# A change to a kernel

A Trainium2 kernel in raw Bass. Each change is traced through the code before it is run; then its result is given, and at the end why.

## The inputs

From the reference program:

~~~python
D_MODEL = 1024
BATCH = 1
SEQ = 1024
DEPTH = 1
DEC_BATCH = 8
DEC_SEQ = 4
PAST_LEN = 1024
PAGE_SIZE = 128
PLE_DIM = 256
GROUP_W = D_MODEL // 4
CONV_W = 3
POOL_WINDOWS = (2, 4, 8, 16)
POOL_GW = GROUP_W // len(POOL_WINDOWS)
POOL_BUF = max(POOL_WINDOWS) - 1
DSA_HEADS = 4
DSA_HD = GROUP_W // DSA_HEADS
IDX_HEADS = 8
IDX_HD = 64
IDX_SCALE = IDX_HEADS ** -0.5 * IDX_HD ** -0.5
TOPK_MAX = 256
DIFF_HEADS = 4
DIFF_VD = GROUP_W // DIFF_HEADS
DIFF_QD = DIFF_VD // 2
D_FF = 2816
Q_BLOCK = 128
EPS = 1e-6
SPLIT_SIZES = (GROUP_W, GROUP_W, GROUP_W,
               GROUP_W,
               DSA_HEADS * DSA_HD, DSA_HD, DSA_HD,
               IDX_HEADS * IDX_HD, IDX_HEADS, IDX_HD,
               DIFF_HEADS * 2 * DIFF_QD, DIFF_HEADS * 2 * DIFF_QD, DIFF_HEADS * DIFF_VD)
D_IN = sum(SPLIT_SIZES)
kernel_name = 'hymba_style_hybrid_decode_step'
~~~

The reference program's inputs, by name, type and shape:

~~~text
x_prompt: float32 [1, 1024, 1024]
x_sample: float32 [8, 4, 1024]
state_conv_a: float32 [1, 8, 2, 256]
state_pool: float32 [1, 8, 15, 256]
state_ffn: float32 [1, 8, 2, 2816]
cache_c_k: float32 [80, 1, 128, 64]
cache_c_v: float32 [80, 1, 128, 64]
cache_c_idx: float32 [80, 1, 128, 64]
cache_d_k: float32 [80, 1, 128, 4, 64]
cache_d_v: float32 [80, 1, 128, 4, 64]
page_table: int32 [8, 8]
p_prompt: float32 [1, 1, 1024, 256]
p_sample: float32 [1, 8, 4, 256]
norm_mix: float32 [1, 1024]
w_in: float32 [1, 1024, 2760]
conv_a: float32 [1, 3, 256]
pool_maps: float32 [1, 4, 64, 64]
pool_scale: float32 [1, 256]
diff_lambda: float32 [1, 4, 32]
diff_subln: float32 [1, 64]
w_out: float32 [1, 1024, 1024]
norm_ffn: float32 [1, 1024]
w_gate: float32 [1, 1024, 2816]
w_up: float32 [1, 1024, 2816]
conv_ffn: float32 [1, 3, 2816]
w_down: float32 [1, 2816, 1024]
norm_ple: float32 [1, 1024]
w_ple_gate: float32 [1, 1024, 1024]
w_ple: float32 [1, 256, 1024]
norm_final: float32 [1024]
~~~

## The kernel

This version passes the check below. Parts that the changes do not touch are left out, as marked.

~~~python
import math
from contextlib import ExitStack
import numpy as np
import concourse.bass as bass
from concourse import mybir
P = 128
D = 1024
KC = D // P
SEQ, DB, DT = 1024, 8, 4
NS = DB * DT
NT = SEQ + NS
QT = SEQ // P
# ... lines 13 to 28 left out
NA = TA * P
NB = NT - NA
NBP = SEQ - NA
CB = NB // 2
TC = NT // 3
PROJ = ([(name, c) for c in range(2) for name in ("gc", "gh", "gb")] + [("ka", 0)] + [("qi", j) for j in range(4)]
        + [("cv", 0), ("dv", 0), ("dv", 1), ("pv", 0), ("pv", 1), ("dk", 0), ("dk", 1), ("dq", 0), ("dq", 1), ("cq", 0), ("cq", 1)])
NZ = len(PROJ)
# ... lines 37 to 43 left out
TILES = list(range(TA, QT))
# ... lines 45 to 50 left out
W_OUT = NZ
W_FF = W_OUT + KC
W_PLE = W_FF + 3 * FC
W_PG = W_PLE + 2
W_DA = W_PG + KC
# ... lines 56 to 61 stand in the diff
OUTS = {"y": (KC, P, NT), "st_mix": (P, 2, 1 + DB, 17), "st_ffn": (P, FC, 1 + DB, 2), "c_k": (HD, NT), "c_v": (HD, NT),
        "c_idx": (HD, NT), "d_k": (2, P, NT), "d_v": (2, P, NT)}
def layout(pieces):
    at, out = 0, {}
# ... lines 66 to 74 left out
PARAM, PARAM_N = layout([("g_mix", KC), ("g_ffn", KC), ("g_ple", KC), ("g_final", KC), ("conv_a", 6),
                         ("pool_scale", 2), ("conv_ffn", FC * 3), ("subln", 1)])
def ff_block(kind, f, half=0):
    g = f // 2
# ... lines 79 to 85 stand in the diff
    QUANTA += [("pb", b, c, 24, len(ORDER) - 1) for c in range(2)]
# ... lines 87 to 93 stand in the diff
        SKIPPED.append(len(ORDER) - 1)
    QUANTA.append((kind, f, 0, KC if f < FSPLIT else 3 * KC, len(ORDER) - 1))
def add_down(g, part):
    if g < QUADS:
        ORDER.append(W_DA + 4 * g + part)
        SKIPPED.append(len(ORDER) - 1)
        QUANTA.extend(("d", g, 2 * part + m, 4, len(ORDER) - 1) for m in range(2))
    else:
        ORDER.append(ff_block("d", FSPLIT + 2 * (g - QUADS), part))
        QUANTA.extend(("d", g, 4 * part + m, 6, len(ORDER) - 1) for m in range(4))
def down_of(f):
    return f // 4 if f < FSPLIT else QUADS + (f - FSPLIT) // 2
def add_downs(f):
    if f == FSPLIT - 1 or 4 <= f < FSPLIT:
        add_down(f // 4 - 1, f % 4)
    elif f >= FSPLIT + 2:
        add_down(down_of(f) - 1, f % 2)
    elif f >= FSPLIT:
# ... lines 112 to 124 left out
Q_OF = {q[:3]: n for n, q in enumerate(QUANTA)}
NQ = len(QUANTA)
NFIRST = len(ORDER)
LAST_Q = {q[4]: n for n, q in enumerate(QUANTA)}
FIRST_Q = {q[4]: n for n, q in reversed(list(enumerate(QUANTA)))}
# ... lines 130 to 137 left out
diff_pairs_left = list(range(DB // 2))
# ... lines 139 to 144 left out
pairs_left = list(range(DB // 2))
# ... lines 146 to 155 left out
NU_A = 4
# ... lines 157 to 179 left out
MM = [(n, j) for n, q in enumerate(QUANTA) for j in range(q[3]) if q[0] != "pa"]
LENGTH = [CB if QUANTA[n][0] == "pb" else 4 * NA if QUANTA[n][4] in SKIPPED else NA for n, _ in MM]
N_PB, N_OUT = 2 * NZ * 24, KC * 24
# ... lines 183 to 200 left out
for n in range(NZ):
# ... lines 202 to 209 left out
for n in range(NZ, NQ):
    kind, f, c = QUANTA[n][:3]
# ... lines 212 to 217 left out
        at = put(FREE_AT, min(DONE[gate] + 1, limit(gate + 2)), gate)
        at = put(CONV_AT, min(at + 1, last), f)
        at = put(TANH_AT, min(at + 1, last), f)
        tanh_at = at
        at = put(MUL_AT, min(max(at, DONE[n] + 1), last), f)
# ... lines 223 to 226 left out
for s in range(NZ + 2, NFIRST):
    if s in SKIPPED:
        continue
    first = limit(FIRST_Q[s])
    at = put(HI_AT, min(DONE[LAST_Q[s - 3]] + 2, first), s)
    put(LO_AT, min(at + 1, first), s)
X_HI_AT = START[Q_OF["u", FSPLIT - 1, 0]]
FIRST_SPLIT = QUANTA[Q_OF["g", FSPLIT, 0]][4]
# ... lines 235 to 239 left out
A_STAGES = ["sign"] + list(range(15)) + ["ties"] + list(range(15, BITS)) + ["mask"]
B_STAGES = ([("sign", j) for j in range(NTOP)] + list(range(15)) + [("ties", 0), ("ties", 1)] + list(range(15, BITS))
            + ["found"] + [(what, j) for j in (NTOP - 1, 0) for what in ("need", "mask")])
def stage_places(stages, first, last, places):
    slots = [(n, p) for n in range(first, last) for p in places]
    weights = [{"sign": 4, "ties": 8, "mask": 6, "found": 2}.get(s[0] if type(s) is tuple else s, 4) for s in stages]
# ... lines 246 to 286 left out
def chunks(n):
    kind, i, h = ITEMS[n]
    return {"none": 0, "sdiff": 2, "sdsa": 1}.get(kind, 1 if i < 4 else 2 if i < 6 else 3)
# ... lines 290 to 295 left out
for n in range(NN):
# ... lines 297 to 301 left out
    USES += MISC_AT.get(n, [])
# ... lines 303 to 310 left out
    return use[0] in ("so", "y", "wcol", "dsum") or use[0] == "tr" and use[2] == 1
# ... lines 312 to 314 left out
def build(nc, d):
# ... lines 316 to 318 left out
    with ExitStack() as ctx:
        def sb(name, shape, dt=f32):
            return ctx.enter_context(nc.sbuf_tensor(name, shape, dt))
        def sem(name):
            return ctx.enter_context(nc.semaphore(name))
        AT_H = 0
        AT_XA = AT_H + KC * NT
        AT_XB = AT_XA + 2 * KC * NA
        AT_Z = AT_XB + 2 * KC * NB
# ... lines 328 to 333 left out
        def at(name, shape, word, dt=f32):
            n = 1
            for a in shape[1:]:
                n *= a
            assert word + n <= MEM
            return nc.alloc_sbuf_tensor_at(name, shape, dt, offset=base + 4 * word)
        H = at("H", [P, KC, NT], AT_H)
# ... lines 341 to 347 stand in the diff
        wl = at("wl", [P, 3, KC, P], AT_W, f32r)
        wh = at("wh", [P, 3, KC, P], AT_W + 3 * KC * P, f32r)
        TN_a, TN_b = at("TN_a", [P, 3, NA], AT_TN), at("TN_b", [P, 3, NB], AT_TN)
# ... lines 351 to 356 left out
        SC = at("SC", [P, SC_N], AT_XB)
        PT_b = at("PT_b", [P, 2, SEQ], AT_XB + SC_N)
        gu_a, gu_rest_a = at("gu_a", [P, 6, NA], AT_XB + SC_N + 2 * SEQ), at("gu_rest_a", [P, 2, NA], AT_Z + (GH + 1) * NT)
        gs_a, gs_rest_a = at("gs_a", [P, 6, NA], AT_XB + SC_N + 2 * SEQ, f32r), at("gs_rest_a", [P, 2, NA], AT_Z + (GH + 1) * NT, f32r)
        kring = at("kring", [P, 4, NPG, PAGE], AT_XB + SC_N)
        JUNK = AT_XB + SC_N + 2 * SEQ + 6 * NA
# ... lines 363 to 389 left out
        Y_out_a, Y_out_b = at("Y_out_a", [P, KC, NA], AT_XA), at("Y_out_b", [P, KC, NB], AT_XB)
# ... lines 391 to 407 left out
        stats = sb("stats", [P, 20])
        diag_s = sb("diag_s", [NS, NS])
        eps = sb("eps", [P, 1])
        neghalf = sb("neghalf", [P, QT])
        subln = sb("subln", [P, 1])
        ps8 = ctx.enter_context(nc.psum_tensor("ps", [P, 8, 512], f32))
# ... lines 414 to 427 left out
        def flat(u, rows=slice(0, P)):
            return ps8[rows, 2 * (u % 2):2 * (u % 2) + 2].rearrange("p a b -> p (a b)")
        samples = lambda a: a[:, SEQ:NT].rearrange("p (b t) -> p b t", t=DT)
        part_a, part_b = slice(0, NA), slice(NA, NT)
        class Chain:
# ... lines 433 to 446 left out
                self.n += 1
                ins.then_inc(self.sem, 1)
                return self.n
# ... lines 450 to 457 stand in the diff
        w_raw = [sem(f"w_raw{s}") for s in range(3)]
        w_hi, w_lo = sem("w_hi_split"), sem("w_lo_split")
        dense_mm = sem("dense_products")
        w_used = sem("w_used")
        evac = sem("evacuated")
        def split_hi(act, slot, load_no):
            act.wait_ge(w_raw[slot], 16 * load_no)
            nc.scalar.activation(wh[:, slot], wr[:, slot], ACT.Copy).then_inc(w_hi, 1)
        def hi_of(act, s):
            split_hi(act, s % 3, s // 3 + 1)
        def split_lo(dve, s, slot):
            dve.wait_ge(w_hi, split_no(s) + 1)
            nc.vector.tensor_tensor(wl[:, slot], wr[:, slot], wh[:, slot].bitcast(f32), ALU.subtract).then_inc(w_lo, 1)
        def lo_of(dve, s):
            split_lo(dve, s, s % 3)
        def load_block(sp, block, slot):
            src = d["weights"][block] if type(block) is int else d["weights"][bass.ds(block, 1)].rearrange("o p k m -> p (o k) m")
            sp.dma_start(wr[:, slot], src).then_inc(w_raw[slot], 16)
        def three(t, w_at, x_at, k):
            return ((wh, wl, wh)[t])[:, w_at, k], (x_at[0], x_at[0], x_at[1])[t]
        class Norm:
            def __init__(self, signals, turn, src, gain, rows, sums, factors, split=None, out=None):
                self.turn, self.signals = turn, signals
                self.src, self.gain, self.rows, self.sums, self.factors = src, p_(gain), rows, sums, factors
                self.split, self.out = split, out
                self.width = factors.shape[-1]
                self.full, self.rest = self.width // P, self.width % P
                self.sq, self.sum, self.stat, self.std, self.diag, self.bcast, self.xn, self.hi, self.lo, self.rec = signals
            def until(self, eng, signal, value):
                unsplit = KC * (self.signals is first_norms and self.turn > 1 and signal in (self.hi, self.lo))
                each = {self.sq: KC, self.sum: KC - 1, self.xn: KC, self.hi: KC, self.lo: KC}.get(signal, 1)
                eng.wait_ge(signal, self.turn * each + value - unsplit)
            def tiles(self):
                return [(t, P if t < self.full else self.rest) for t in range(self.full + (self.rest > 0))]
            def square(self, act, k):
# ... lines 493 to 506 stand in the diff
                    self.until(dve, self.sum, k - 1)
                nc.vector.tensor_tensor(self.rows[0], self.rows[0], self.rows[1 + k % 2], ALU.add).then_inc(self.sum, 1)
            def pe_sums(self, pe):
                self.until(pe, self.sum, KC - 1)
# ... lines 511 to 513 left out
            def act_stat(self, act):
                self.until(act, self.stat, 1)
                last = nc.scalar.activation(stats[:, 0:self.full], self.sums[:, 0:self.full], ACT.Identity, bias=eps[:, :], scale=1.0 / D)
                if self.rest:
                    last = nc.scalar.activation(stats[0:NS, QT:QT + 1], self.sums[0:NS, self.full:self.full + 1], ACT.Identity,
                                                bias=eps[0:NS, :], scale=1.0 / D)
                last.then_inc(self.std, 1)
            def pool(self, pool):
                self.until(pool, self.std, 1)
                last = nc.gpsimd.tensor_tensor(stats[:, 10:10 + self.full], stats[:, 0:self.full], neghalf[:, 0:self.full], ALU.pow)
                if self.rest:
                    last = nc.gpsimd.tensor_tensor(stats[0:NS, 10 + QT:11 + QT], stats[0:NS, QT:QT + 1], neghalf[0:NS, 0:1], ALU.pow)
                last.then_inc(self.rec, 1)
            def dve_diag(self, dve):
                self.until(dve, self.rec, 1)
                n = self.full
                last = nc.vector.tensor_tensor(self.rows[0][:, 0:n * P].rearrange("p (t c) -> p t c", c=P),
                                               c_("ident").unsqueeze(1).to_broadcast([P, n, P]),
                                               stats[:, 10:10 + n].unsqueeze(2).to_broadcast([P, n, P]), ALU.mult)
                if self.rest:
                    last = nc.vector.tensor_scalar(diag_s[:, :], c_("ident", NS)[:, 0:NS], stats[0:NS, 10 + QT:11 + QT], None, ALU.mult)
                last.then_inc(self.diag, 1)
            def pe_bcast(self, pe):
                self.until(pe, self.diag, 1)
                for t, w in self.tiles():
                    rhs = self.rows[0][:, t * P:(t + 1) * P] if t < self.full else diag_s[:, :]
                    last = nc.tensor.matmul(self.factors[:, t * P:t * P + w], ones[0:w, :], rhs, start=True, stop=True)
                last.then_inc(self.bcast, 1)
            def dve_scale(self, dve, k):
                if k == 0:
                    self.until(dve, self.bcast, 1)
                if k >= 2 and not self.out:
                    self.until(dve, self.lo, k - 1)
                nc.vector.scalar_tensor_tensor(self.out[k] if self.out else self.rows[1 + k % 2], self.src(k), self.gain[:, k:k + 1], self.factors,
                                               ALU.mult, ALU.mult).then_inc(self.xn, 1)
            def act_hi(self, act, k):
                self.until(act, self.xn, k + 1)
                nc.scalar.activation(self.split[0][:, k], self.rows[1 + k % 2], ACT.Copy).then_inc(self.hi, 1)
            def dve_lo(self, dve, k):
                self.until(dve, self.hi, k + 1)
                nc.vector.tensor_tensor(self.split[1][:, k], self.rows[1 + k % 2], self.split[0][:, k].bitcast(f32),
                                        ALU.subtract).then_inc(self.lo, 1)
            def dve_split(self, dve, first, last):
                for k in range(first, last):
                    self.dve_scale(dve, k)
                    if k:
                        self.dve_lo(dve, k - 1)
                if last == KC:
                    self.dve_lo(dve, KC - 1)
        def norm_signals(name):
            return [sem(f"{name}_{what}") for what in ("squares", "sums", "stat", "std", "diag", "bcast", "scaled", "hi", "lo", "rec")]
# ... lines 565 to 567 left out
        norm_a = Norm(first_norms, 0, lambda k: H[:, k, part_a], "g_mix", tn(TN_a), bank(0), bank(1)[:, 0:NA], (xh_a, xl_a))
        norm_b = Norm(second_norms, 0, lambda k: H[:, k, part_b], "g_mix", [Z[:, QI + r, part_b] for r in range(3)], bank(2),
                      two(4, 2)[:, 0:NB], (xh_b, xl_b))
        norm_ffn_a = Norm(first_norms, 1, lambda k: H[:, k, part_a], "g_ffn", tn(TN_a), bank(7), bank(5)[:, 0:NA], (xh_a, xl_a))
        norm_ffn_b = Norm(second_norms, 1, lambda k: H[:, k, part_b], "g_ffn", tn(TN_b), bank(2), two(6, 2)[:, 0:NB], (xh_b, xl_b))
        norm_ple_a = Norm(first_norms, 2, lambda k: H[:, k, part_a], "g_ple", tn(TR_a), bank(3), bank(3)[:, 0:NA], (xh_a, xl_a))
# ... lines 574 to 601 left out
        def maps_of(n):
            return {"none": 0, "dsa": 1}.get(ITEMS[n][0], 2)
# ... lines 604 to 624 left out
        def split_no(s):
            return s - sum(a < s for a in SKIPPED) if type(s) is int else s - len(SKIPPED)
# ... lines 627 to 634 left out
        def freed(n):
            kind, f, c = QUANTA[n][:3]
            return {"pa": (evac, f + 1), "pb": (evac, NZ + 2 * f + c + 1), "out": (h_out_a, f + 1), "g": (ag_cp, f + 1),
                    "u": (a_mul, f + 1), "d": (h_ffn_a, KC * f + c + 1)}[kind]
        def dense_bank(n):
            return bank({2: 3, 3: 2}.get(n, 6 + n % 2))
        def pe_quantum(pe, n, j):
            kind, f, c, count, s = QUANTA[n]
            out = dense_bank(n)
            if j == 0:
                if s in SKIPPED:
# ... lines 646 to 653 stand in the diff
                    pe.wait_ge(a_mul, 4 * f + count)
                elif kind == "d":
                    pe.wait_ge(ag_lo, 2 * (f - QUADS) + 2)
            k, t = j // 3, j % 3
            if (kind, f) == ("out", 0) and t == 0:
                pe.wait_ge(y_lo_a, k + 1)
            if (kind, f) == ("g", 0):
                norm_ffn_a.until(pe, norm_ffn_a.xn, j + 1)
            if (kind, f) == ("g", FSPLIT) and t == 0:
                pe.wait_ge(xs_lo, k + 1)
            if kind == "d" and f >= QUADS:
                cols = slice(0, NA)
                chunk_no = FSPLIT + 2 * (f - QUADS) + k
                w, x = three(t, s % 3, (gate_up_split(chunk_no, True), gate_up_split(chunk_no, False)), 4 * k + c % 4)
            elif kind in ("g", "u") and f >= FSPLIT:
                cols = slice(0, NA)
                w, x = three(t, s % 3, (xl_a[:, k], xh_a[:, k]), k)
            elif kind == "d":
                cols = slice(0, NA)
                rows = 8 // count
                w, x = wr[:, s % 3, rows * j + c % rows], gate_up_a(4 * f + j)
# ... lines 675 to 704 stand in the diff
            for a in issue(place):
                pe_quantum(pe, *MM[a])
        def z_of(name, j):
            return {"gc": (Z, GC), "gh": (Z, GH), "gb": (H, GB), "qi": (Z, QI), "cv": (Z, CV), "dv": (Z, DV), "pv": (H, PV),
                    "dk": (Z, DK), "dq": (H, DQ), "cq": (H, CQ)}[name], j
        def act_evacuate(act, n):
            kind, f, c, count, s = QUANTA[n]
            act.wait_ge(dense_mm, n + 1)
            name, j = PROJ[f]
            cols, w = (part_a, NA) if kind == "pa" else (slice(NA + c * CB, NA + (c + 1) * CB), CB)
            src = bank(6 + n % 2)[:, 0:w]
            if n == RAW:
                act.wait_ge(evac, RAW)
            if name in ("cv", "dv"):
                act.wait_ge(conv_done, 2 if kind == "pa" else 4)
            if name == "ka":
                for half in range(2):
                    r = slice(HD * half, HD * half + HD)
                    nc.scalar.activation(Z[r, KC2, cols], src[0:HD], ACT.Copy)
                    last = nc.scalar.activation(Z[r, KI2, cols], src[HD:P], ACT.Copy)
            else:
                (where, slot), j = z_of(name, j)
# ... lines 727 to 751 stand in the diff
                if kind == "pb":
                    act_evacuate(act, n)
                if kind == "g":
                    act.wait_ge(dense_mm, n + 1)
                    if f >= 2:
                        act.wait_ge(a_mul, f - 1)
                    nc.scalar.activation(ge_a[:, f % 2, 2:2 + NA], bank(6 + n % 2)[:, 0:NA], ACT.Copy).then_inc(ag_cp, 1)
        def act_dense(act, place):
            for f in TANH_AT.get(place, ()):
# ... lines 761 to 764 left out
            for f in GU_HI_AT.get(place, ()):
                act.wait_ge(a_mul, f + 1)
                nc.scalar.activation(gate_up_split(f, True), gate_up_a(f), ACT.Copy).then_inc(ag_hi, 1)
            for s in HI_AT.get(place, ()):
                if s == FIRST_SPLIT:
                    act.wait_ge(pv_mm, real(SDIFF[-1]) + 1)
                hi_of(act, s)
            if place == X_HI_AT:
                act.wait_ge(tr_mm, TR_OF["sot", SDIFF[-1]] + 1)
                norm_ffn_a.until(act, norm_ffn_a.xn, KC)
                for k in range(KC):
                    nc.scalar.activation(xl_a[:, k], x_a[:, k], ACT.Copy).then_inc(xs_hi, 1)
        row_scale = Z[:, KC2, NA:2 * NA]
        def dve_evacuate(dve, n):
            where, slot = z_of(*PROJ[n])[0]
            dve.wait_ge(dense_mm, n + 1)
# ... lines 781 to 808 stand in the diff
                if kind == "out":
                    if f == 0:
                        dve.wait_ge(x_again_a, 16 * KC)
                    dve.wait_ge(dense_mm, n + 1)
# ... lines 813 to 818 left out
            for f in MUL_AT.get(place, ()):
# ... lines 820 to 833 left out
        def dve_dense(dve, link, place):
            for f in CONV_AT.get(place, ()):
                dve_gate_conv(dve, link, f)
            for f in MUL_AT.get(place, ()):
                if not MUL_FIRST[f]:
                    dve_gate_mul(dve, link, f)
            for f in GU_LO_AT.get(place, ()):
                dve.wait_ge(ag_hi, f - FSPLIT + 1)
                nc.vector.tensor_tensor(gate_up_split(f, False), gate_up_a(f), gate_up_split(f, True).bitcast(f32), ALU.subtract).then_inc(ag_lo, 1)
            for s in LO_AT.get(place, ()):
                lo_of(dve, s)
            if place == X_LO_AT:
                dve.wait_ge(dense_mm, Q_OF["u", FSPLIT - 1, 0] + 1)
                for k in range(KC):
                    dve.wait_ge(xs_hi, k + 1)
                    nc.vector.tensor_tensor(xh_a[:, k], x_a[:, k], xl_a[:, k].bitcast(f32), ALU.subtract).then_inc(xs_lo, 1)
# ... lines 850 to 873 left out
        def dve_conv(dve, link, c, second):
            cols, w = (part_b, NBP) if second else (part_a, NA)
            first = cols.start
            dve.wait_ge(evac, NZ + 2 * PROJ.index(("gb", c)) + 2 if second else PROJ.index(("gb", c)) + 1)
            n = 2 + w + (DB * 6 if second else 0)
            off = 0 if second else 3 * NA
            buf = at_scratch(off, 2 * n)
            U, T = buf[:, 0:n], buf[:, n:2 * n]
            k = p_("conv_a")[:, 3 * c:3 * c + 3]
            tok = lambda a: samples(a)
            if second:
                Us, Ts = (a[:, 2 + w:n].rearrange("p (b t) -> p b t", t=6) for a in (U, T))
                dve.wait_ge(s_early, 16)
                nc.vector.tensor_copy(U[:, 0:2], utail[:, c])
                nc.vector.tensor_copy(Us[:, :, 0:2], early_("st_conv").rearrange("p (c b t) -> p c b t", c=2, t=2)[:, c])
                nc.vector.tensor_tensor(Us[:, :, 2:6], tok(Z[:, GC + c]), tok(Z[:, GH + c]), ALU.mult)
            else:
                nc.vector.memset(U[:, 0:2], 0.0)
            link(nc.vector.tensor_tensor(U[:, 2:2 + w], Z[:, GC + c, first:first + w], Z[:, GH + c, first:first + w], ALU.mult))
            if not second:
                nc.vector.tensor_copy(utail[:, c], U[:, w:w + 2])
            link(nc.vector.tensor_scalar(T[:, 0:n - 2], U[:, 0:n - 2], k[:, 0:1], None, ALU.mult))
            link(nc.vector.scalar_tensor_tensor(T[:, 0:n - 2], U[:, 1:n - 1], k[:, 1:2], T[:, 0:n - 2], ALU.mult, ALU.add))
            link(nc.vector.scalar_tensor_tensor(T[:, 0:n - 2], U[:, 2:n], k[:, 2:3], T[:, 0:n - 2], ALU.mult, ALU.add))
            if second:
                nc.vector.tensor_tensor(tok(H[:, GB + c]), tok(H[:, GB + c]), Ts[:, :, 0:DT], ALU.mult)
                nc.vector.tensor_copy(ST[:, c, 0, 0:2], U[:, w:w + 2])
                nc.vector.tensor_copy(ST[:, c, 1:1 + DB, 0:2], Us[:, :, 4:6])
            nc.vector.tensor_tensor(H[:, GB + c, first:first + w], H[:, GB + c, first:first + w], T[:, 0:w], ALU.mult).then_inc(conv_done, 1)
            dve.wait_ge(conv_done, 2 * second + c + 1)
        def at_scratch(off, n):
            return scratch[:, off:off + n]
        def dve_pool(dve, link, c, second):
            cols, w = (part_b, NBP) if second else (part_a, NA)
            first = cols.start
            dve.wait_ge(evac, NZ + 2 * PROJ.index(("pv", c)) + 2 if second else PROJ.index(("pv", c)) + 1)
# ... lines 910 to 926 left out
            def double(dst, src, step):
                link(nc.vector.tensor_tensor(dst[:, 0:n - 2 * step + 1], src[:, 0:n - 2 * step + 1],
                                             src[:, step:n - step + 1], ALU.add))
            def finish(half, sums, win):
                r = slice(HD * half, HD * half + HD)
                inv = c_("inv_w")[r, c:c + 1]
                off = 16 - win
                if not second:
                    table = c_("inv_cnt")[r, 16 * c:16 * c + 16]
                    link(nc.vector.tensor_tensor(small[r, 0:16], sums[r, off:off + 16], table, ALU.mult))
                    link(nc.vector.tensor_tensor(small[r, 0:16], small[r, 0:16], x[r, 0:16], ALU.subtract))
                last = nc.vector.scalar_tensor_tensor(x[r], sums[r, off:off + w], inv, x[r], ALU.mult, ALU.subtract)
# ... lines 939 to 961 left out
        def pe_misc(pe, use):
            pe_use(pe, use)
            kind = use[0]
            if kind == "v":
                t = use[1]
                w, cols = (P, slice(t * P, t * P + P)) if t < QT else (NS, slice(SEQ, NT))
                pe.wait_ge(evac, NZ if t < TA else NZ + 2 * PROJ.index(("dv", 1)) + 2)
                for j, slot in enumerate((DV, DV + 1, CV)):
                    last = nc.tensor.transpose(use_at(use)[0:w, j * P:(j + 1) * P], Z[:, slot, cols], c_("ident"))
            if kind == "maps":
# ... lines 972 to 974 left out
                cols = part_a if half == 0 else slice(NA + (half - 1) * CB, NA + half * CB)
# ... lines 976 to 985 left out
        def act_misc(act, use):
# ... lines 987 to 993 left out
            if kind == "maps":
                c, half = use[1:]
                cols = part_a if half == 0 else slice(NA + (half - 1) * CB, NA + half * CB)
# ... lines 997 to 1002 left out
        def idx_cols(u):
            i, a, w, p = UNITS[u]
            src = relu_a if u < NU_A else relu_b
            dst = SC_a[:, a:a + w] if u < NU_A else SC[:, SC_AT[i] + a:SC_AT[i] + a + w]
            return src[:, u % 2, :, 0:w], dst
        def pe_idx_unit(pe, u):
            i, a, w, p = UNITS[u]
            if u == 0:
                pe.wait_ge(evac, NZ)
            if u == NU_A:
                pe.wait_ge(evac, 3 * NZ)
# ... lines 1014 to 1020 left out
        def act_idx_unit(act, u):
# ... lines 1022 to 1028 left out
            nc.scalar.activation(idx_cols(u)[0], ps8[:, b:b + 2, 0:w], ACT.Relu, scale=IDX_SCALE).then_inc(idx_relu, 1)
# ... lines 1030 to 1055 left out
        def act_idx_samples(act):
            act.wait_ge(evac, NZ + 2 * PROJ.index(("qi", 3)) + 2)
# ... lines 1058 to 1464 left out
        def act_sample_back(act, n):
            i = ITEMS[n][1]
            act.wait_ge(tr_mm, TR_OF["sot", n] + 1)
            nc.scalar.activation(so[:, 2 * i:2 * i + 2].rearrange("p b (c r) -> p c b r", c=2),
                                 use_at(("sot", n))[:, 0:128].rearrange("p (c b r) -> p c b r", c=2, b=2), ACT.Copy).then_inc(use_cp, 1)
# ... lines 1470 to 1478 left out
        def act_transposed(act, n, c):
# ... lines 1480 to 1485 left out
            pt, src = probs_t(n), use_at(("tr", n, c))
# ... lines 1487 to 1512 left out
        def act_mix_a(act):
# ... lines 1514 to 1517 left out
            for k in range(KC):
                nc.scalar.activation(xh_a[:, k], H[:, k, part_a], ACT.Copy).then_inc(y_hi_a, 1)
        def dve_mix_a(dve):
            for k in range(KC):
                dve.wait_ge(y_hi_a, k + 1)
                nc.vector.tensor_tensor(xl_a[:, k], H[:, k, part_a], xh_a[:, k].bitcast(f32), ALU.subtract).then_inc(y_lo_a, 1)
# ... lines 1524 to 1562 left out
        def dve_maxima(dve, link, n):
# ... lines 1564 to 1571 left out
            for m in range(maps_of(n)):
                u = unit(n, m)
                dve.wait_ge(qk_mm, u + 1)
                src, top = flat(u), mx[:, c + m:c + m + 1]
# ... lines 1576 to 1728 left out
        def pool_mixers(pool, place):
# ... lines 1730 to 1736 left out
            for name, src, block_name, j in STORES:
                if place == pos_after(block_name, j) + 1:
                    pool.wait_ge(evac, NZ + 2 * PROJ.index((block_name, j)) + 2)
                    pool.dma_start(d[name][j] if name[0] == "d" else d[name], src).then_inc(outs_stored, 16)
# ... lines 1741 to 1766 left out
        def idx_page(eng, b, g):
            if b < 2 and g == 0:
                eng.wait_ge(pt_in, 16)
                eng.wait_ge(dense_mm, 3 * NZ)
# ... lines 1771 to 1805 left out
        def sp_second_part(sp):
# ... lines 1807 to 1809 left out
            for place in range(NPOS):
                if place == 0:
                    sp.wait_ge(dense_mm, NZ)
# ... lines 1813 to 1843 left out
        def product_b(pe, first_bank, slot, ready=None):
            order = [(k, c) for k in range(KC) for c in range(2)] if ready else [(k, c) for c in range(2) for k in range(KC)]
            for k, c in order:
                if ready and c == 0:
                    ready(k)
                cols = slice(c * CB, (c + 1) * CB)
# ... lines 1850 to 1853 left out
        def act_mix_b(act):
            act.wait_ge(dy, 2)
            act.wait_ge(use_cp, len(USES))
            for k in range(KC):
                if k == 2:
                    hi_of(act, OB)
                nc.scalar.activation(xh_b[:, k], H[:, k, part_b], ACT.Copy).then_inc(y_hi_b, 1)
            hi_of(act, OB + 1)
        def dve_mix_b(dve):
            for k in range(KC):
# ... lines 1864 to 1867 left out
                nc.vector.tensor_tensor(xl_b[:, k], H[:, k, part_b], xh_b[:, k].bitcast(f32), ALU.subtract).then_inc(y_lo_b, 1)
# ... lines 1869 to 1899 left out
        def act_out(act):
            for m in range(KC):
# ... lines 1902 to 1913 left out
                if m == 4:
                    act.wait_ge(pa_in, 32)
                    for k in range(2):
                        nc.scalar.activation(ph_a[:, k], praw_a[:, k], ACT.Copy).then_inc(p_hi, 1)
# ... lines 1918 to 1933 left out
        def act_ple_a(act, m):
            act.wait_ge(ple_mm, m + 1)
            nc.scalar.activation(PP_a[:, m], bank(4 + m % 2)[:, 0:NA], ACT.Copy).then_inc(ple_cp, 1)
        def two_chunks(a):
            return a.rearrange("p (c t) -> p c t", c=2)
        def dve_out(dve):
            for m in range(KC):
# ... lines 1941 to 1951 left out
                if m == 5:
                    for k in range(2):
                        dve.wait_ge(p_hi, k + 1)
                        nc.vector.tensor_tensor(pl_a[:, k], praw_a[:, k], ph_a[:, k].bitcast(f32), ALU.subtract).then_inc(p_lo, 1)
# ... lines 1956 to 1998 left out
        def pe_down(pe, g, s):
# ... lines 2000 to 2002 left out
            for m in range(KC):
# ... lines 2004 to 2006 left out
                for c in range(2):
# ... lines 2008 to 2010 left out
                    for q in range(2):
                        cols = slice(c * CB, (c + 1) * CB)
# ... lines 2013 to 2017 left out
        def act_gate_up(act, g, s):
            for q in range(2):
# ... lines 2020 to 2027 left out
                nc.scalar.activation(e[:, 2 + NBP:].rearrange("p (b t) -> p b t", t=6)[:, :, 2:6],
                                     bank(1)[:, REST:CB].rearrange("p (b t) -> p b t", t=DT), ACT.Copy).then_inc(g_cp, 1)
# ... lines 2030 to 2039 left out
                nc.scalar.activation(ah_b[:, s % 2, q], gu_b[:, q], ACT.Copy).then_inc(b_hi, 1)
# ... lines 2041 to 2077 left out
        def dve_rest(dve, g, q, s):
            dve.wait_ge(b_hi, 2 * g + q + 1)
            nc.vector.tensor_tensor(al_b[:, s % 2, q], gu_b[:, q], ah_b[:, s % 2, q].bitcast(f32), ALU.subtract).then_inc(b_lo, 1)
        def dve_down(dve, g, s):
            for m in range(KC):
# ... lines 2083 to 2086 left out
                for c in range(2):
# ... lines 2088 to 2091 left out
                    cols = H[:, m, NA + c * CB:NA + (c + 1) * CB]
                    nc.vector.tensor_tensor(cols, cols, down_bank(v), ALU.add).then_inc(h_ffn, 1)
# ... lines 2094 to 2174 left out
        def pe_ple_b(pe):
            pe.wait_ge(p_lo, 4)
            norm_ple_b.until(pe, norm_ple_b.std, 1)
            for m in range(KC):
# ... lines 2179 to 2181 left out
                for c in range(2):
# ... lines 2183 to 2185 left out
                    for q in range(2):
                        cols = slice(c * CB, (c + 1) * CB)
# ... lines 2188 to 2225 left out
        def act_tail(act):
            for m in range(KC):
# ... lines 2228 to 2233 left out
                if 3 <= m < 7:
                    norm_ple_b.act_hi(act, m - 3)
                if m == 2:
                    act.wait_ge(pb_in, 32)
                    for k in range(2):
                        nc.scalar.activation(ph_b[:, k], praw_b[:, k], ACT.Copy).then_inc(p_hi, 1)
            for m in range(KC):
                for c in range(2):
                    v = 2 * m + c
                    act.wait_ge(ple_mm, KC + v + 1)
                    nc.scalar.activation(PP_b[:, m, c * CB:(c + 1) * CB], bank(2 + v % 4)[:, 0:CB], ACT.Copy).then_inc(ple_cp, 1)
                act.wait_ge(h_ple_a, m + 1)
                norm_final_a.square(act, m)
                if m < 4:
                    norm_ple_b.act_hi(act, m + 4)
                if m % 4 == 3:
                    hi_of(act, PL + m // 4 + 2)
            for m in range(KC):
                act.wait_ge(w_used, MLP_USED + m + 1)
                if m + 2 < KC:
                    hi_of(act, PG + m + 2)
# ... lines 2255 to 2258 left out
                if m == 1:
                    norm_ple_b.until(act, norm_ple_b.diag, 1)
                    norm_final_a.act_stat(act)
                if m:
                    act.wait_ge(h_ple, m)
                    norm_final_b.square(act, m - 1)
            act.wait_ge(h_ple, KC)
            norm_final_b.square(act, KC - 1)
            norm_final_a.until(act, norm_final_a.diag, 1)
            norm_final_b.act_stat(act)
        def dve_gate_a(dve, link, m):
            lo_of(dve, GA + m + 2)
# ... lines 2271 to 2273 left out
        def dve_tail(dve, link):
            for m in range(KC):
                for k in {0: range(1, 5), 1: range(5, KC)}.get(m, ()):
# ... lines 2277 to 2280 left out
                if m >= 3:
                    norm_ple_b.dve_split(dve, m - 3, m - 2)
                if m == 2:
                    for k in range(2):
                        dve.wait_ge(p_hi, 2 + k + 1)
                        nc.vector.tensor_tensor(pl_b[:, k], praw_b[:, k], ph_b[:, k].bitcast(f32), ALU.subtract).then_inc(p_lo, 1)
            for m in range(KC):
                if m:
                    norm_final_a.add(dve, m)
                if m < 3:
                    norm_ple_b.dve_split(dve, m + 5, m + 6)
                if m % 4 == 3:
                    lo_of(dve, PL + m // 4 + 2)
            for m in range(KC):
                if m + 2 < KC:
                    lo_of(dve, PG + m + 2)
# ... lines 2297 to 2310 left out
        def sp_store(sp):
            for k in range(KC):
                norm_final_b.until(sp, norm_final_b.xn, k + 1)
# ... lines 2314 to 2316 left out
        def _(sp):
            for k in range(KC):
                sp.dma_start(H[:, k, part_a], d["xT"][k, :, part_a]).then_inc(x_loaded[k // 2], 16)
# ... lines 2320 to 2323 left out
            for k in range(KC):
                sp.dma_start(H[:, k, part_b], d["xT"][k, :, part_b]).then_inc(xb_loaded[k // 2], 16)
            for n in range(3, NZ + 3):
# ... lines 2327 to 2333 left out
        def _(pool):
            pool.dma_start(par[:, :], d["params"]).then_inc(s_gain, 16)
# ... lines 2336 to 2339 left out
            norm_a.pool(pool)
# ... lines 2341 to 2344 left out
            norm_b.pool(pool)
# ... lines 2346 to 2357 left out
            pool.wait_ge(outs_stored, 16 * 7)
            pool.wait_ge(mix_stored, 16)
            pool.wait_ge(st_stored, 16)
# ... lines 2361 to 2375 stand in the diff
                act_mixers(act, place)
                act_dense(act, place)
                act_stage(act, *divmod(place, 4))
# ... lines 2379 to 2385 left out
        def _(dve):
            nc.vector.memset(eps[:, :], EPS)
# ... lines 2388 to 2393 left out
            link = chain.link
            dve.wait_ge(s_gain, 16)
            for k in range(KC):
# ... lines 2397 to 2408 stand in the diff
                dve_mixers(dve, chain, place)
                dve_dense(dve, link, place)
            dve_mix_b(dve)
# ... lines 2412 to 2455 left out
        at, n = CONST[name]
# ... lines 2457 to 2488 left out
        at, n = EARLY[name]
# ... lines 2490 to 2508 left out
        at, n = PARAM[name]
# ... lines 2510 to 2570 left out
~~~

## The check

Each version is built for the chip and then run in the instruction-level simulator with its race detector on. The run must end, and the outputs must be finite and agree with the reference within bounds. A version can fail by a data race, a semaphore race, a deadlock, NaN or inf, wrong values, a read of memory that it has not written, or a refusal by the build. The simulator fills memory that was never written with NaN and refuses most reads of bytes that still belong to an earlier tile.

## Change 1, to the kernel above

~~~diff
--- before.py
+++ after.py
@@ -56,6 +56,7 @@
 GROUPS = FC // 2
 FSPLIT = 12
 RAW = 4
+NORM_B_ROWS = {4: (0, 1), 5: (2,), 6: (3, 4), 7: (5, 6), 8: (7,)}
 QUADS = FSPLIT // 4
 DOWNS = QUADS + (FC - FSPLIT) // 2
 NW = W_DA + 4 * QUADS
@@ -79,7 +80,7 @@
     if kind == "d":
         return W_FF + 6 * g + (8 if g < GROUPS - 1 else 4) + half
     return W_FF + (0 if g == 0 else 6 * g - 2) + 2 * (f % 2) + (kind == "u")
-QUANTA = [("pa", n, 0, 24, n) for n in range(NZ)]
+QUANTA = [("pa", n, 0, KC if n < RAW else 3 * KC, n) for n in range(NZ)]
 ORDER = list(range(NZ))
 for b in range(NZ):
     ORDER.append(b)
@@ -87,7 +88,7 @@
 for m in range(KC):
     ORDER.append(W_OUT + m)
     QUANTA.append(("out", m, 0, 24, len(ORDER) - 1))
-SKIPPED = []
+SKIPPED = list(range(RAW))
 def add_product(kind, f):
     ORDER.append(ff_block(kind, f))
     if f < FSPLIT:
@@ -341,7 +342,7 @@
         xh_a, xl_a = at("xh_a", [P, KC, NA], AT_XA, f32r), at("xl_a", [P, KC, NA], AT_XA + KC * NA, f32r)
         x_a = at("x_a", [P, KC, NA], AT_XA)
         xh_b, xl_b = at("xh_b", [P, KC, NB], AT_XB, f32r), at("xl_b", [P, KC, NB], AT_XB + KC * NB, f32r)
-        xh_raw, xl_raw = at("xh_raw", [P, KC, NA], AT_XB, f32r), at("xl_raw", [P, KC, NA], AT_XB + KC * NA, f32r)
+        x_raw = at("x_raw", [P, KC, NA], AT_XB)
         xh, xl = at("xh", [P, KC, NT], AT_XA, f32r), at("xl", [P, KC, NT], AT_XA + KC * NT, f32r)
         Z = at("Z", [P, NZS, NT], AT_Z)
         wr = at("wr", [P, 3, KC, P], AT_W)
@@ -450,8 +451,7 @@
             def until(self, mark):
                 self.eng.wait_ge(self.sem, mark)
         s_const, s_early, pt_in = sem("constants_loaded"), sem("early_constants"), sem("page_table_loaded")
-        s_gain, row_set = sem("gains_loaded"), sem("row_factors_a")
-        raw_hi, raw_lo = sem("raw_rows_hi"), sem("raw_rows_lo")
+        s_gain, raw_set, row_set = sem("gains_loaded"), sem("raw_rows_set"), sem("row_factors_a")
         outs_stored = sem("outputs_stored")
         x_loaded, xb_loaded = ([sem(f"x_loaded{name}{k}") for k in range(KC // 2)] for name in "ab")
         ones_set, masks_set = sem("ones_set"), sem("masks_set")
@@ -493,14 +493,9 @@
                 if k >= 3:
                     self.until(act, self.sum, k - 2)
                 nc.scalar.activation(self.rows[0 if k == 0 else 1 + k % 2], self.src(k), ACT.Square).then_inc(self.sq, 1)
-            def act_raw(self, act, k):
-                if k == 0:
-                    act.wait_ge(s_gain, 16)
-                nc.scalar.activation(xh_raw[:, k], self.src(k), ACT.Copy, scale=self.gain[:, k:k + 1]).then_inc(raw_hi, 1)
             def dve_raw(self, dve, k):
-                dve.wait_ge(raw_hi, k + 1)
-                nc.vector.scalar_tensor_tensor(xl_raw[:, k], self.src(k), self.gain[:, k:k + 1], xh_raw[:, k].bitcast(f32),
-                                               ALU.mult, ALU.subtract).then_inc(raw_lo, 1)
+                dve.wait_ge(x_loaded[k // 2], 32)
+                nc.vector.tensor_scalar(x_raw[:, k], self.src(k), self.gain[:, k:k + 1], None, ALU.mult).then_inc(raw_set, 1)
             def add(self, dve, k):
                 self.until(dve, self.sq, k + 1)
                 if k > 1:
@@ -646,8 +641,8 @@
                     pe.wait_ge(w_raw[s % 3], 16 * (s // 3 + 1))
                 else:
                     pe.wait_ge(w_lo, split_no(s) + 1)
-                if n >= 4:
-                    pe.wait_ge(*freed(n - 2))
+                if n >= RAW:
+                    pe.wait_ge(*freed(n - 2 if n >= RAW + 2 else n - RAW))
                 if (kind, f) == ("g", 0):
                     pe.wait_ge(h_out_a, KC)
                 if kind == "d" and f < QUADS:
@@ -675,30 +670,33 @@
             elif kind in ("g", "u"):
                 cols = slice(0, NA)
                 w, x = wr[:, s % 3, j], x_a[:, j]
+            elif n < RAW:
+                cols = slice(0, NA)
+                w, x = wr[:, s % 3, j], x_raw[:, j]
             elif kind == "pb":
                 cols = slice(0, CB)
                 w, x = three(t, s % 3, (xh_b[:, k, c * CB:(c + 1) * CB], xl_b[:, k, c * CB:(c + 1) * CB]), k)
             else:
                 cols = slice(0, NA)
-                w, x = three(t, s % 3, (xh_raw[:, k], xl_raw[:, k]) if n < RAW else (xh_a[:, k], xl_a[:, k]), k)
+                w, x = three(t, s % 3, (xh_a[:, k], xl_a[:, k]), k)
             last = nc.tensor.matmul(out[:, cols], w, x, start=j == 0, stop=j == count - 1)
             if j == count - 1:
                 last.then_inc(dense_mm, 1)
         def pe_first_projection(pe):
             for n in range(NZ):
-                for j in range(24):
-                    if n == 0 and j % 3 == 0:
-                        pe.wait_ge(raw_lo, j // 3 + 1)
+                for j in range(QUANTA[n][3]):
+                    if n == 0:
+                        pe.wait_ge(raw_set, j + 1)
                     if n == RAW and j % 3 == 0:
                         norm_a.until(pe, norm_a.lo, j // 3 + 1)
-                    if (n, j) == (1, 12):
+                    if (n, j) == (1, 3):
                         norm_a.pe_sums(pe)
-                    if (n, j) == (2, 12):
+                    if (n, j) == (2, 1):
                         norm_a.pe_bcast(pe)
                     pe_quantum(pe, n, j)
-                if n == 7:
+                if n == 9:
                     norm_b.pe_sums(pe)
-                if n == 10:
+                if n == 12:
                     norm_b.pe_bcast(pe)
             norm_b.until(pe, norm_b.lo, KC)
         def pe_dense(pe, place):
@@ -727,25 +725,18 @@
                 last = nc.scalar.activation(where[:, slot + j, cols], src, ACT.Copy)
             last.then_inc(evac, 1)
         def act_first_projection(act):
-            for n in range(NZ + 1):
+            for n in range(RAW, NZ + 1):
                 if n > RAW:
                     act_evacuate(act, n - 1)
-                if 3 <= n + 2 < NZ + 2:
+                if n < NZ:
                     hi_of(act, n + 2)
-                if n == 1:
-                    norm_a.until(act, norm_a.bcast, 1)
-                    nc.scalar.activation(row_scale, norm_a.factors, ACT.Copy).then_inc(row_set, 1)
-                if n in (1, 2):
-                    for k in range(4 * n - 4, 4 * n):
-                        norm_a.act_hi(act, k)
-                if 3 <= n < 7:
-                    for k in (2 * n - 6, 2 * n - 5):
-                        act.wait_ge(xb_loaded[k // 2], 32)
-                        norm_b.square(act, k)
-                if n == 8:
+                for k in NORM_B_ROWS.get(n, ()):
+                    act.wait_ge(xb_loaded[k // 2], 32)
+                    norm_b.square(act, k)
+                if n == 10:
                     norm_b.act_stat(act)
-                if 11 <= n < 19:
-                    norm_b.act_hi(act, n - 11)
+                if 13 <= n < 21:
+                    norm_b.act_hi(act, n - 13)
         def act_free(act, place):
             for n in FREE_AT.get(place, ()):
                 kind, f, c = QUANTA[n][:3]
@@ -781,28 +772,20 @@
             dve.wait_ge(row_set, 1)
             nc.vector.tensor_tensor(where[:, slot + PROJ[n][1], part_a], dense_bank(n)[:, 0:NA], row_scale, ALU.mult).then_inc(evac, 1)
         def dve_first_projection(dve, link):
-            for n in range(NZ + 1):
-                if 3 <= n + 2 < NZ + 2:
+            for n in range(RAW, NZ + 1):
+                if n < NZ:
                     lo_of(dve, n + 2)
-                if n == 1:
-                    for m in range(RAW - 2):
-                        dve_evacuate(dve, m)
-                if n in (2, 3):
-                    dve_evacuate(dve, RAW - 4 + n)
-                if n in (1, 2):
-                    norm_a.dve_split(dve, 4 * n - 4, 4 * n)
-                if 3 <= n < 7:
-                    for k in (2 * n - 6, 2 * n - 5):
-                        if k:
-                            norm_b.add(dve, k)
-                if n == 9:
+                for k in NORM_B_ROWS.get(n, ()):
+                    if k:
+                        norm_b.add(dve, k)
+                if n == 11:
                     norm_b.dve_diag(dve)
-                if 11 <= n < 19:
-                    norm_b.dve_split(dve, n - 11, n - 10)
-                if n in (3, 6):
-                    dve_conv(dve, link, n // 3 - 1, False)
-                if n in (16, 17):
-                    dve_pool(dve, link, n - 16, False)
+                if 13 <= n < 21:
+                    norm_b.dve_split(dve, n - 13, n - 12)
+                if n in (8, 10):
+                    dve_conv(dve, link, int(n == 10), False)
+                if n in (15, 21):
+                    dve_pool(dve, link, int(n == 21), False)
         def dve_free(dve, link, place):
             for n in FREE_AT.get(place, ()):
                 kind, f, c = QUANTA[n][:3]
@@ -2361,15 +2344,17 @@
         @block.scalar
         def _(act):
             act.wait_ge(ones_set, 1)
+            nc.scalar.activation(stats[:, 19:20], eps[:, :], ACT.Square)
             for k in range(KC):
                 act.wait_ge(x_loaded[k // 2], 32)
                 norm_a.square(act, k)
-                norm_a.act_raw(act, k)
-                if k == 1:
-                    hi_of(act, 0)
-            hi_of(act, 1)
             norm_a.act_stat(act)
-            hi_of(act, 2)
+            norm_a.until(act, norm_a.bcast, 1)
+            nc.scalar.activation(row_scale, norm_a.factors, ACT.Copy).then_inc(row_set, 1)
+            for k in range(KC):
+                norm_a.act_hi(act, k)
+                if k in (2, 6):
+                    hi_of(act, RAW + k // 4)
             act_first_projection(act)
             for place in range(NPOS):
                 act_free(act, place)
@@ -2397,12 +2382,15 @@
                 norm_a.dve_raw(dve, k)
                 if k:
                     norm_a.add(dve, k)
-                if k == 0:
-                    lo_of(dve, 0)
-            lo_of(dve, 1)
             dve.wait_ge(s_const, 16)
             norm_a.dve_diag(dve)
-            lo_of(dve, 2)
+            norm_a.dve_split(dve, 0, 4)
+            lo_of(dve, RAW)
+            dve_evacuate(dve, 0)
+            norm_a.dve_split(dve, 4, KC)
+            lo_of(dve, RAW + 1)
+            for m in range(1, RAW):
+                dve_evacuate(dve, m)
             dve_first_projection(dve, link)
             for place in range(NPOS):
                 dve_free(dve, link, place)
~~~

### Trace

1. Hunks in order.
 - `NORM_B_ROWS` is a new schedule table.
 - `QUANTA` gives pa 0..3 only `KC`=8 products.
 - `SKIPPED` starts as [0,1,2,3], which moves `split_no`.
 - `x_raw` (fp32, KC*NA words at AT_XB) replaces `xh_raw`/`xl_raw`.
 - Semaphore `raw_set` replaces `raw_hi`/`raw_lo`.
 - `act_raw` goes, and `dve_raw` becomes a `tensor_scalar`.
 - `pe_quantum` has a new bank-free wait and new operands for n<RAW.
 - `pe_first_projection` moves the norm_a and norm_b reductions.
 - The ACT and DVE first-projection loops start at RAW, and conv, pool and norm_b are re-timed.
 - The ACT prologue gains a Square into `stats[:,19:20]`, the `row_scale` copy and the norm_a hi splits.
 - The DVE prologue gains the norm_a splits, `lo_of(4)`, `lo_of(5)` and the evacuations of 0..3.

2. Split counts. `split_no(4)` = 4-4 = 0, so `lo_of(4)` waits w_hi>=1 and PE at n=4 waits w_lo>=1. Block 5 gives 2 and block 6 gives 3. ACT issues `hi_of(4)` at k=2, `hi_of(5)` at k=6, then 6 at n=4 up to NZ+1 at n=NZ-1. DVE issues 4, 5, then 6..NZ+1. `HI_AT` resumes at NZ+2. No number is skipped or repeated. Later entries of `SKIPPED` are still appended, and the non-int branch subtracts `len(SKIPPED)`, which includes the four.

3. Are wh and wl slots overwritten while PE reads them? Blocks 4, 5 and 6 go to slots 1, 2 and 0, none of which held split weights, since products 0..3 read `wr`. Block 7 (slot 1) is split at ACT n=5 after `act_evacuate(4)`, which waits dense_mm>=5. That covers the reader of block 4. At n=21, block 23 follows evacuation 20. DVE inherits the order through w_hi.

4. Does reloading `wr` respect the raw products? Block 3 goes into slot 0, so its load must follow product 0. The waits after `for n in range(3, NZ + 3):` are left out. A wait on dense_mm, or one aware of `SKIPPED`, is sound; a bare count of w_lo would need block 4 split before block 3 is loaded. The lines are unseen, so nothing can be charged here, but it remains a risk. The older skipped down blocks already had no split on which their reload could wait.

5. Operand legality. `wr` and `x_raw` are both fp32 in SBUF, and the output columns are 0..NA of one bank, the form that the skipped g and u products use. start is j==0 and stop is j==7 with count 8. Each product still increments dense_mm once. `tensor_scalar` takes a [P,1] fp32 gain after `dve.wait_ge(s_gain, 16)`.

6. First PE trips. n=0, j=0 waits w_raw[0]>=16 and raw_set>=1; j=7 waits raw_set>=8. DVE supplies these between its adds, and each add needs only ACT squares. n=1, j=3 runs `pe_sums` after sum 7. n=2, j=1 runs `pe_bcast`; diag needs ACT std, the Pool reciprocal and the DVE, none of which waits for product 2. Since n=0 waited raw_set 8, products 1..3 see all of x_raw.

7. PSUM banks. Products 0..3 use banks 6, 7, 3, 2. At n=4 PE waits `freed(0)`, evac>=1, for bank 6; at n=5 `freed(1)`, evac>=2, for bank 7; at n=6 `freed(4)`, evac>=5; afterwards n-2. DVE gives evac 1..4, and ACT adds 5 only after `act.wait_ge(evac, RAW)`, so no mixed increments satisfy these waits. norm_b sums use bank 2 after product 9, whose `freed(7)` implies evac>=8, hence product 3 was evacuated. norm_b factors use banks 4 and 5.

8. Prologue deadlock. ACT copies `row_scale`, then act_hi(0..2), then `hi_of(4)`. DVE scales 0..3 and writes lo 0..2; scale 3 needs lo 2, which needs hi 2, already given. `lo_of(4)` needs `hi_of(4)`, whose load needs product 1, already past `pe_sums`. Then evacuation 0 needs row_set, given earlier. Scale 4 needs lo 3, met by chunks 0..2. `hi_of(5)` sits before act_hi(7), and its load follows product 2. DVE can reach xn 8 with hi 7 given, then lo 7, then `lo_of(5)`. No cycle appears here.

9. Who reads bank 1 after `pe_bcast`? ACT now runs `norm_a.until(act, norm_a.bcast, 1)` and copies `norm_a.factors`. DVE runs `norm_a.dve_split(0, 4)`, whose first scale waits the same bcast>=1 and reads the same PSUM. Before the change, DVE evacuated 0 and 1 first and so waited `row_set`; that order is gone. Both accesses are reads, so no value depends on their order. The Trainium skill's PSUM page says that ACT and DVE reads in one bank and quadrant collide on hardware, reads included. Whether the simulator's detector reports a read pair is not printed. This is the most exposed access of the change.

10. Is H overwritten early? Evacuation 2 (gb, 0) writes `H[:, GB, part_a]`. It comes after `dve_split(4, KC)` on DVE, and ACT finished its squares before bcast. `row_scale` sits in part b of KC2, written by ACT before row_set; ACT rewrites that slot only in the pb round, after evac RAW.

11. norm_b schedule. ACT squares 0,1 at n=4, 2 at 5, 3,4 at 6, 5,6 at 7 and 7 at 8. Square 4 waits sum 2, from add(2) at DVE n=5; square 6 waits sum 4, from add(4) at n=6; square 7 waits sum 5, from n=7. PE sums after product 9, ACT stat at n=10, DVE diag at n=11, PE bcast after product 12, splits at 13..20. DVE at n=11 first needs `hi_of(13)`, given after product 10, so PE's wait for diag is met. act_hi(k) and scale k share trip 13+k; at n=20 `last == KC` adds lo 7. PE's final lo wait is met.

12. x_raw against xh_b. norm_b's first hi write is at ACT n=13, after evacuation 12 waited dense_mm>=13, so the readers of x_raw have finished.

13. Conv and pool. Conv 0 at n=8 needs evac 3; conv 1 at n=10 needs evac 6. ACT's cv evacuation, product 11 at n=12, waits conv_done 2, which DVE n=10 gives needing only `hi_of(12)`. Pool 0 at n=15 needs evac 15, from ACT n=15 before `hi_of(17)`. Pool 1 at n=21 needs 16. The aliasing of `scratch` is left out; xh_b is filled around pool 0 as it was around the old pools.

14. The added Square writes column 19; stats uses 0..8 and 10..18. It reads eps, set first in the DVE block. The ones_set producer is left out, but ACT already waited for it before the first square.

15. Weighing. The counts, banks, slots and waits agree. The riskiest new access is the DVE read of bank 1 beside ACT's copy; only `norm_a.until(..., bcast, 1)` orders each behind the writer, which suffices for the data but does not keep the two reads apart. The unseen loader wait comes second. The forecast is a pass, with a bank conflict as the likeliest failure.

Verdict before the run: it passes the check (chance of passing: 60 in 100).

### Result

The version failed with a data race.

~~~text
PsumBankConflict: PSUM bank conflict (core 0): Activation READ(ps) and the earlier DVE READ(ps) both use PSUM bank 1, partitions 0-31, and nothing orders them: the earlier instruction is DVE instruction #23 and engine Activation is only synchronized with DVE instructions through #21.
Prior Instruction I-7215 : DVE TensorScalarPtr out=[dt.float32@TN_a_62_set+768:[[1152, 128], [1, 384]]] in=[dt.float32@H_49_set+1056:[[8448, 128], [1, 384]], dt.float32@par_set+1:[[107, 128], [1, 1]], dt.float32@ps_set+512:[[4096, 128], [1, 384]]] op0=AluOpType.mult reverse0=False op1=AluOpType.mult reverse1=False apply_transpose=False is_tensor_scalar_addr=False is_scalar_tensor_tensor=True is_tensor_tensor_scan=False negate_second_output=False  update:S[norm0_scaled]++1
Current Instruction I-5003 : ACT Activation wait:S[norm0_bcast]>=1 out=[dt.float32@Z_58_set+384:[[12672, 128], [1, 384]]] in=[dt.float32@ps_set+512:[[4096, 128], [1, 384]], 0, 1, 0] func=ActivationFunctionType.Copy  update:S[row_factors_a]++1
~~~

## Trying a fix

Step 9 found this fault. DVE's I-7215 is a `dve_scale` from `norm_a.dve_split(dve, 0, 4)`, ACT's I-5003 the `row_scale` copy. Both read bank 1 behind `norm0_bcast` alone. DVE must wait for `row_set` before that split, as its former leading evacuations did.

~~~diff
--- before.py
+++ after.py
@@ -2385,4 +2385,5 @@
             dve.wait_ge(s_const, 16)
             norm_a.dve_diag(dve)
+            dve.wait_ge(row_set, 1)
             norm_a.dve_split(dve, 0, 4)
             lo_of(dve, RAW)
~~~

With `row_set` counted first, every norm_a scale on DVE follows ACT's read of bank 1. The copy needs only `bcast`, whose `dve_diag` comes before the new wait, so no cycle arises, and no count changes. A pass is likelier than not; the remaining risk is a second fault hidden later, in the left-out weight loads or in the moved conv and pool scratch. Chance of passing: 77 in 100.

The patched version passed the check.

The run confirms that `dve.wait_ge(row_set, 1)` before the first split removes the reported conflict and that no later fault shows in the simulator; the patched version was not run on a chip. The patch cures the fault and gives up only the overlap of ACT's copy with the first scales. The `row_set` wait in `dve_evacuate` is now redundant but harmless. The forecast's risk in left-out loads and scratch was a guess.

## Why change 1 failed

The deciding rule is on the Trainium skill's PSUM page: ScalarE and VectorE reads of one bank and quadrant collide, with error 1004 and mostly wrong data in the colliding reads. By that page a chip would raise the error and could return wrong data if the reads overlap. Before the change, the `row_set` wait in `dve_evacuate`, reached at n == 1 ahead of the first `dve_split`, kept them apart.

The trace in hindsight. Step 9 found the exact pair and the lost order ("that order is gone") but counted it only as a risk. Its "no value depends on their order" holds only if the two reads do not overlap: the PSUM page that the step cites next says colliding readers mostly get wrong data. Step 15 repeated the error with "which suffices for the data". Step 9 also left open whether the checker reports two reads. The page counts reads against reads, which was reason enough to forecast that the check would report the pair.

The missing order could also be read from the code. No semaphore orders ACT's copy against the DVE scales for k=0 and k=1. The first wait that puts DVE behind the copy is in `dve_lo(dve, 0)`, for the `act_hi` that follows the copy, and it comes after both scales. The finding deserved to decide the forecast instead of being named its likeliest exception.

The recounted split numbers, evac thresholds, norm_b sums and bank assignments of steps 2, 7 and 11 hold. Step 4's loader risk did not prove to be a fault in simulation: the patch does not touch the loader, and the patched version passed.

To carry over. When a change moves a wait past other work, list every PSUM bank that the waiting engine reads as well as writes. Two different engines that use the same bank and quadrant need an order even when both only read; waiting on the same semaphore for the writer does not give one.
